# A change to a kernel

A Trainium2 kernel in raw Bass. Each change is traced through the code before it is run; then its result is given, and at the end why.

## The inputs

From the reference program:

~~~python
D_MODEL = 1024
BATCH = 1
SEQ = 256
DEPTH = 2
CTX_LEN = 256
GRID_W = 64
HEAD_DIM = 64
D_CONV = 256
CONV_W = 3
H_NA = 6
WIN_R_MAX = 8
WIN_C = 16
H_Q = 6
H_KV = 2
WINDOW = 128
BLK_Q = 128
ROPE_BASE = 10000.0
D_NA = H_NA * HEAD_DIM
D_SW = H_Q * HEAD_DIM
D_KV = H_KV * HEAD_DIM
D_MIX = D_CONV + D_NA + D_SW
N_BRANCH = 3
IN_COLS = 3 * D_CONV + 3 * D_NA + D_SW + 2 * D_KV + N_BRANCH * D_MODEL
N_GROUPS = 4
EXP_PER_GROUP = 8
N_EXPERTS = N_GROUPS * EXP_PER_GROUP
TOP_K = 2
D_EXPERT = 256
MOE_BLK = 256
EPS = 1e-6
NEG_INF = -1e30
kernel_name = "hybrid_conv_natten_swa_hmoe_dit"
_drawn_inputs = setup_inputs
def setup_inputs(seed: int = 0) -> dict:
    key = jax.random.key(seed)
    ks = jax.random.split(key, 26)
    f32 = jnp.float32
    def nrm(k, shape, scale):
        return jax.random.normal(k, shape, f32) * scale
    w_branch = jnp.concatenate([
        nrm(ks[12], (DEPTH, D_CONV, D_MODEL), D_CONV ** -0.5),
        nrm(ks[13], (DEPTH, D_NA, D_MODEL), D_NA ** -0.5),
        nrm(ks[14], (DEPTH, D_SW, D_MODEL), D_SW ** -0.5)], axis=1)
    return {
        "x": nrm(ks[0], (BATCH, SEQ, D_MODEL), 1.0),
        "c": nrm(ks[1], (BATCH, D_MODEL), 1.0),
        "ctx": nrm(ks[2], (BATCH, CTX_LEN, D_MODEL), 1.0),
        "c_ctx": nrm(ks[3], (D_MODEL,), 1.0),
        "w_mod": nrm(ks[4], (DEPTH, D_MODEL, 6 * D_MODEL), 0.5 * D_MODEL ** -0.5),
        "b_mod": nrm(ks[5], (DEPTH, 6 * D_MODEL), 0.02),
        "g_attn": 1.0 + nrm(ks[6], (DEPTH, D_MODEL), 0.05),
        "g_ffn": 1.0 + nrm(ks[7], (DEPTH, D_MODEL), 0.05),
        "w_in": nrm(ks[8], (DEPTH, D_MODEL, IN_COLS), D_MODEL ** -0.5),
        "conv_w": nrm(ks[9], (DEPTH, CONV_W, D_CONV), CONV_W ** -0.5),
        "rpb": nrm(ks[10], (DEPTH, H_NA, 2 * WIN_R_MAX - 1, 2 * WIN_C - 1), 0.1),
        "sinks": nrm(ks[11], (DEPTH, H_Q), 0.5),
        "w_branch": w_branch,
        "w_o": nrm(ks[15], (DEPTH, D_MODEL, D_MODEL), D_MODEL ** -0.5),
        "w_rg": nrm(ks[16], (DEPTH, D_MODEL, N_GROUPS), D_MODEL ** -0.5),
        "b_rg": nrm(ks[17], (DEPTH, N_GROUPS), 0.01),
        "w_re": nrm(ks[18], (DEPTH, D_MODEL, N_EXPERTS), D_MODEL ** -0.5),
        "b_re": nrm(ks[19], (DEPTH, N_EXPERTS), 0.01),
        "w_e_gate": nrm(ks[20], (DEPTH, N_EXPERTS, D_MODEL, D_EXPERT), D_MODEL ** -0.5),
        "w_e_up": nrm(ks[21], (DEPTH, N_EXPERTS, D_MODEL, D_EXPERT), D_MODEL ** -0.5),
        "w_e_down": nrm(ks[22], (DEPTH, N_EXPERTS, D_EXPERT, D_MODEL), D_EXPERT ** -0.5),
        "g_final": 1.0 + nrm(ks[23], (D_MODEL,), 0.05),
    }
def setup_inputs(seed=0):
    import zlib
    import numpy as np
    out = dict(_drawn_inputs(seed))
    spreads = {}
    factors = {'rpb': 23.741, 'sinks': 40.637, 'b_rg': 28.707, 'b_re': 7.946}
    for name, (base, spread) in spreads.items():
        noise = np.random.default_rng([zlib.crc32(name.encode()), seed]).standard_normal(out[name].shape)
        drawn = base * np.exp(spread * noise) if base else spread * noise
        out[name] = __import__('jax').numpy.asarray(drawn.astype(out[name].dtype))
    for name, factor in factors.items():
        out[name] = (out[name] * factor).astype(out[name].dtype)
    return out
~~~

## The kernel

This version passes the check below. Parts that the changes do not touch are left out, as marked.

~~~python
from contextlib import ExitStack
import numpy as np
import concourse.bass as bass
from concourse import mybir
P = 128
D = 1024
KD = D // P
SEQ, CTX, DEPTH = 256, 256, 2
NTOK = SEQ + CTX
GRID_W, HD, D_CONV, CONV_W = 64, 64, 256, 3
H_NA, WIN_R_MAX, WIN_C = 6, 8, 16
H_Q, H_KV, WINDOW = 6, 2, 128
# ... lines 13 to 19 left out
NG, EPG = 4, 8
NE = NG * EPG
NR = NG + NE
DE = 256
# ... lines 24 to 26 left out
RPB_R, RPB_C = 2 * WIN_R_MAX - 1, 2 * WIN_C - 1
ROWS = SEQ // GRID_W
# ... lines 29 to 37 stand in the diff
MAIN = NE * CAP
SPILL = [2 * NTOK // CAP, 2 * SEQ // CAP]
ROWS_D = MAIN + SPILL[0] * CAP
NBK = NTOK // CAP
# ... lines 42 to 44 left out
U32 = mybir.dt.uint32
ALU = mybir.AluOpType
# ... lines 47 to 53 stand in the diff
         "upper": (p[:, None] < p[None, :]).astype(np.float32)}
    rot = np.zeros((P, P))
# ... lines 56 to 72 left out
    kc = np.arange(GRID_W)[None]
    c["mask_na"] = np.where((kc >= start[:, None]) & (kc < start[:, None] + WIN_C), 0.0, NEG)
    k = np.arange(SEQ)[None]
# ... lines 76 to 81 stand in the diff
MOD_IN = [[(0, 2), (0, 4), (0, 3), (0, 5), (1, 1), (1, 0)], [(1, 2), (1, 4), (1, 3), (1, 5)]]
MODS = [(0, 1), (0, 0)] + MOD_IN[0] + MOD_IN[1]
# ... lines 84 to 111 left out
STREAM = weight_stream()
AT = {key: j for j, key in enumerate(STREAM)}
# ... lines 114 to 162 left out
QT = [4, 2]
QN = [q * P for q in QT]
QT0 = [0, 4]
# ... lines 166 to 171 left out
def lin(i, first, per):
    return first if i is None else i * per + first
def program(nc, t, out):
    ctx = ExitStack()
    with ctx:
        def sb(name, shape, dt=F32):
            return ctx.enter_context(nc.sbuf_tensor(name, shape, dt))
        def rounded(name, shape):
            with nc.sbuf_tensor(name + "_r", shape, F32R) as view:
                pass
# ... lines 182 to 188 stand in the diff
        for name, n in CONST_COLS.items():
            C[name] = consts[:, at:at + n]
            at += n
        ident = C["ident"]
        ring = sb("ring", [P, SLOTS, KD * CW])
        X = sb("X", [P, 4, D])
        h_hi = sb("h_hi", [P, KD, NTOK], F32R)
        h_lo = sb("h_lo", [P, KD, NTOK], F32R)
        w_hi = sb("w_hi", [P, AHEAD, KU, CW], F32R)
        w_lo = sb("w_lo", [P, AHEAD, KU, CW], F32R)
        arena_r, arena = rounded("arena", [P, 20, 512])
# ... lines 200 to 206 stand in the diff
        w_router = sb("w_router", [P, KD, NR])
        b_router = sb("b_router", [P, NR])
        sinks_bc = sb("sinks_bc", [P, H_Q])
# ... lines 210 to 219 left out
        slots_f = sb("slots_f", [P, 2, 4])
        slots_u = sb("slots_u", [P, 2, 4], U32)
# ... lines 222 to 225 left out
        def tile(n, k=1):
            return arena[:, n:n + k, :].rearrange("p a b -> p (a b)")
        vals = arena[:, 16:20, :]
        htok = arena[:, 12:20, :].rearrange("p (t a) b -> p t (a b)", a=2)
        mT = arena[:, 12:20, :]
        mod_scale = [tile(0, 2), tile(4, 2)]
# ... lines 232 to 239 stand in the diff
        spill_h = sb("spill_h", [P, 2, CAP])
        spill_gu = [att[:, KD * DE * b:KD * DE * (b + 1)] for b in range(2)]
        spill_d = arena[:, 16:20, :].rearrange("p a b -> p (a b)")
# ... lines 243 to 261 left out
        banks = ctx.enter_context(nc.psum_tensor("banks", [P, 8, 512], F32))
# ... lines 263 to 333 left out
        rank_done = sem("rank_done")
# ... lines 335 to 344 stand in the diff
        e_up_done = sem("e_up_done")
        silu_ready = sem("silu_ready")
        hid_ready = sem("hid_ready")
        hid_turned = sem("hid_turned")
        hidT_ready = sem("hidT_ready")
        down_done = sem("down_done")
        y_out = sem("y_out")
        y_stored = [sem(f"y_stored{b}") for b in range(2)]
        spill_dma = [sem(f"spill_dma{l}") for l in range(DEPTH)]
        spill_out = [sem(f"spill_out{l}") for l in range(DEPTH)]
        spill_step = [sem(f"spill_step{l}") for l in range(DEPTH)]
# ... lines 356 to 370 left out
        def landed(eng, key, i=None):
            j = AT[key]
            eng.wait_ge(loaded[j % SLOTS], lin(i, LOADED[j], 16 * 3 * UNROLL // SLOTS))
# ... lines 374 to 381 left out
        def mod_chunks(l, s):
# ... lines 383 to 389 stand in the diff
                return unit_done, UNIT_COUNT[u]
            if kind == "branch":
# ... lines 392 to 404 left out
        X_BANK, H_BANK, G_BANK, U_BANK, Y_BANK = 0, 2, 3, 7, 4
        def stores(n, b):
            return 16 * ((n - b + 1) // 2)
# ... lines 408 to 412 left out
        def small_loads(eng, l):
# ... lines 414 to 420 left out
            ):
                eng.dma_start(dst, src).then_inc(small_in[l], 16)
        def load_rev(eng, l, heads=range(H_NA)):
            for r in range(2):
                for h in heads:
                    off = ((l * H_NA + h) * RPB_R + 5 - r) * RPB_C - 48
                    src = bass.AP(t["rpb"].tensor, off, [[1, GRID_W], [RPB_C, 6], [1, GRID_W]])
                    dst = rev[r * GRID_W:(r + 1) * GRID_W, h * 384:(h + 1) * 384]
                    eng.dma_start(dst.rearrange("p (j c) -> p j c", j=6), src).then_inc(rev_in, 16)
# ... lines 430 to 434 left out
        def _(sp):
            def released(key, i=None):
                kind, l, c = key
                if kind == "mod":
                    return mod_done, 4 * MOD_AT[(l, c // 4)] + c % 4 + 1
# ... lines 440 to 446 stand in the diff
                if j >= SLOTS:
                    sp.wait_ge(*released(STREAM[j - SLOTS], i))
                done = loaded[j % SLOTS]
                if kind == "mod":
                    sec, j2 = divmod(c, 4)
                    src = t["w_mod"][l].rearrange("(p k) n -> p k n", k=KD)[:, 2 * j2:2 * j2 + 2, sec * D:(sec + 1) * D]
                    sp.dma_start(mod_chunk(STREAM[j]), src).then_inc(done, 16)
# ... lines 454 to 473 left out
                elif kind == "branch":
                    w = t["w_branch"][l][:, c * CW:(c + 1) * CW]
                    o2 = D_CONV + D_NA
                    sp.dma_start(dst[:, 0:5, :], w[0:o2].rearrange("(k p) n -> p k n", p=P)).then_inc(done, 16)
                    for g in range(2):
                        rows = w[o2 + g * 3 * HD:o2 + (g + 1) * 3 * HD]
                        sp.dma_start(dst[g * HD:(g + 1) * HD, 5:8, :],
                                     rows.rearrange("(t r) n -> r t n", r=HD)).then_inc(done, 16)
                elif kind == "wo":
                    src = t["w_o"][l].rearrange("(k p) n -> p k n", p=P)[:, :, c * CW:(c + 1) * CW]
                    sp.dma_start(dst, src).then_inc(done, 16)
                else:
                    name = {"eg": "w_e_gate", "eu": "w_e_up", "ed": "w_e_down"}[kind]
                    w = t[name][l, c] if e is None else t[name][l][bass.ds(e, 1)].rearrange("a r n -> (a r) n")
                    sp.dma_start(ring[:, j % SLOTS, :], w.rearrange("(p k) n -> p (k n)", p=P)).then_inc(done, 16)
            j = 0
            for l in range(DEPTH):
                first = AT[("eg", l, 6)]
                while j < first:
                    load(j)
                    j += 1
                    if j == SLOTS:
                        small_loads(sp, 0)
# ... lines 497 to 507 stand in the diff
                    j += 1
                sp.wait_ge(meta_ready, l + 1)
                n_spill = sp.value_load(meta[0:1, 0:1], min_val=0, max_val=SPILL[l])
                with sp.If(n_spill > 0):
# ... lines 512 to 518 stand in the diff
                                sp.dma_start(dst, w.rearrange("(p k) n -> p (k n)", p=P)).then_inc(spill_dma[l], 16)
# ... lines 520 to 523 left out
        def _(pool):
            seq = [0]
            def link(ins):
                seq[0] += 1
                ins.then_inc(pool_seq, 1)
                pool.wait_ge(pool_seq, seq[0])
# ... lines 530 to 535 left out
            def mod_bias():
                pool.memset(modr[:, :, :, :], 0.0).then_inc(bias_zero, 1)
                pool.wait_ge(bias_zero, 1)
                for l in range(DEPTH):
# ... lines 540 to 552 stand in the diff
                    mine, count = out_count(l, o)
# ... lines 554 to 563 left out
            def merge(l):
# ... lines 565 to 568 left out
                for k in range(KD):
                    pool.tensor_copy(y_hi[k][:, 0:n], arena[:, Y_TILE[k], 0:n]).then_inc(y_hi_ready, 1)
                for pair in range(4):
# ... lines 572 to 575 left out
                    for half in range(2):
# ... lines 577 to 579 left out
                        pool.tensor_tensor(m, m, sig[4 + half][:, 0:n], ALU.add).then_inc(m_ready, 1)
            def residual(l):
                for c in range(4):
                    for tt in range(QT[l]):
                        r = c * QT[l] + tt
# ... lines 585 to 599 stand in the diff
                pool.wait_ge(rows_done, l + 1)
                for tt in range(QT[l]):
                    for c in range(2):
                        pool.indirect_dma_start(
                            out=got[tt][c], out_offset=None, in_=yd,
                            in_offset=bass.IndirectOffsetOnAxis(ap=slots_u[:, c, tt:tt + 1], axis=0))\
                            .then_inc(got_in[tt], 16)
                for tt in range(QT[l]):
                    pool.wait_ge(y_gated, QT0[l] + tt + 1)
                    pool.tensor_tensor(X[:, tt, :], X[:, tt, :], got[tt][0], ALU.add).then_inc(x_moe, 1)
# ... lines 610 to 622 stand in the diff
            mm, turn = nc.tensor.matmul, nc.tensor.transpose
# ... lines 624 to 778 left out
            def merge(l):
# ... lines 780 to 783 left out
                def bank(pair, r):
# ... lines 785 to 835 left out
            def ranks(l):
# ... lines 837 to 841 left out
                for u in range(QT[l]):
                    ins = mm(banks[:, 1, 4 * NE:5 * NE], C["ones"], both[:, u, :], start=u == 0, stop=u == QT[l] - 1)
# ... lines 844 to 857 stand in the diff
                for k in range(2):
                    ins = turn(banks[:, H_BANK, k * P:k * P + n], hid[b][0:n, k::2], ident[0:n, 0:n])
# ... lines 860 to 867 left out
            def slot_of(key):
                return ring[:, AT[key] % SLOTS, :]
            def pair(kind, l, p, i):
# ... lines 871 to 926 stand in the diff
                pe.wait_ge(y_out, E0[l] + NPAIR)
                n_spill = pe.value_load(meta[0:1, 0:1], min_val=0, max_val=SPILL[l])
                with pe.If(n_spill > 0):
# ... lines 930 to 947 stand in the diff
                    for sec in (1, 0):
# ... lines 949 to 955 left out
                pe.wait_ge(upd_ready, 4 * (QT0[l] + QT[l]))
# ... lines 957 to 959 left out
                pe.wait_ge(slots_ready, l + 1)
# ... lines 961 to 965 left out
        def _(act):
            seq = [0]
            fn = nc.scalar.activation
            def link(ins):
                seq[0] += 1
                ins.then_inc(act_seq, 1)
                act.wait_ge(act_seq, seq[0])
# ... lines 973 to 991 left out
            def norm(m):
# ... lines 993 to 1017 left out
                if ffn:
                    act.wait_ge(small_in[l], SMALL)
                    act.wait_ge(*unit_read(UNIT0[("wo", l, 3)] + UNITS - 1))
                    fn(r_hi, w_router[:, :, :], ACT.Copy).then_inc(router_hi_ready, 1)
                for n, tt in enumerate(NORM_TILES[m]):
                    for half in range(2):
                        act.wait_ge(h_turned, 2 * (N0[m] + n) + half + 1)
                        fn(h_hi[:, 4 * half:4 * half + 4, tt * P:(tt + 1) * P],
                           banks[:, 2 * n + half, :].rearrange("p (k s) -> p k s", k=4), ACT.Copy).then_inc(h_hi_ready, 1)
            def split_w(key, q):
# ... lines 1028 to 1032 left out
                fn(w_hi[:, u % AHEAD, :, :], chunk(key)[:, q * KU:(q + 1) * KU, :], ACT.Copy).then_inc(w_hi_ready, 1)
            def project(l):
                split_ahead(split_w, None, ("in", l, 0))
                for ch in range(10):
                    split_ahead(split_w, ("in", l, ch), ("in", l, ch + 1) if ch < 9 else None)
                    for o, (what, c, arg) in enumerate(OUTS[l]):
                        if by_act(o) and c == ch:
                            act.wait_ge(proj_done, l * N_OUT + o + 1)
                            dst, n = out_place(l, what, c, arg)
# ... lines 1042 to 1049 stand in the diff
                        split_ahead(split_w, None, ("gate", l, 0))
                    if 0 <= s - 1 < n:
# ... lines 1052 to 1079 left out
            def gates(l):
# ... lines 1081 to 1086 left out
                for pair in range(4):
                    for r in range(6):
# ... lines 1089 to 1094 left out
                        fn(sig[r][:, 0:n], banks[:, (12 * pair + r) % 8, 0:n], ACT.Sigmoid).then_inc(sig_ready, 1)
                    if pair < 3:
                        split_ahead(split_w, ("branch", l, pair), AFTER[("branch", l, pair)])
                def merged_hi(q):
                    act.wait_ge(m_ready, 8 * l + q + 1)
                    fn(h_hi[:, q, 0:n], mT[:, q, 0:n], ACT.Copy).then_inc(m_hi_ready, 1)
# ... lines 1101 to 1108 left out
                    split_ahead(split_w, ("wo", l, c), ("wo", l, c + 1) if c < 3 else None)
            def route(l):
# ... lines 1111 to 1116 stand in the diff
                )):
                    act.wait_ge(router_exp_in, 2 * l + r + 1)
                    fn(dst, src, ACT.Exp).then_inc(router_exp, 1)
# ... lines 1120 to 1173 stand in the diff
                        load_rev(act, 1, range(2 * q, 2 * q + 2))
            def spill(l):
                act.wait_ge(meta_ready, l + 1)
                for b in range(2):
                    act.wait_ge(y_stored[b], stores(E0[l] + NPAIR, b))
# ... lines 1179 to 1199 stand in the diff
                act.nop().then_inc(rows_done, 1)
            def weigh(l, tt):
# ... lines 1202 to 1204 left out
                fn(got[tt][1], got[tt][1], ACT.Copy, scale=wts[:, 1, tt:tt + 1]).then_inc(y_weighted, 1)
# ... lines 1206 to 1228 left out
        def _(dve):
            v = nc.vector
            seq = [0]
            def link(ins):
                seq[0] += 1
                ins.then_inc(dve_seq, 1)
                dve.wait_ge(dve_seq, seq[0])
# ... lines 1236 to 1239 left out
            def mod_add(l, sec):
# ... lines 1241 to 1244 left out
                dst = modr[:, l, sec, :]
# ... lines 1246 to 1290 left out
            def project(l):
                split_ahead(split_w, None, ("in", l, 0))
                for ch in range(10):
                    split_ahead(split_w, ("in", l, ch), ("in", l, ch + 1) if ch < 9 else None)
                    for o, (what, c, arg) in enumerate(OUTS[l]):
                        if what != "bias" and c == ch and not by_act(o):
                            dve.wait_ge(proj_done, l * N_OUT + o + 1)
                            dst, n = out_place(l, what, c, arg)
                            v.tensor_copy(dst, banks[:, o % 8, 0:n]).then_inc(out_dve, 1)
# ... lines 1300 to 1306 left out
                for c in range(2):
# ... lines 1308 to 1311 left out
                    v.scalar_tensor_tensor(a[:, :, 0:255], z[:, :, 1:256], convw[:, c, 2:3], a[:, :, 0:255],
                                           ALU.mult, ALU.add).then_inc(conv_done, 1)
                for r, tn in enumerate((T_WQ, T_WQ + 1, T_WQ + 2, T_WK)):
                    x = arena[:, tn, 0:SEQ]
                    dve.wait_ge(rope_mm, 4 * l + r + 1)
                    link(v.tensor_tensor(rope_t[:, r, :], x, C["cos"], ALU.mult))
                    link(v.tensor_tensor(x, banks[:, 4 + r, 0:SEQ], C["sin"], ALU.mult))
# ... lines 1319 to 1326 stand in the diff
                        split_ahead(split_w, None, ("gate", l, 0))
                    if s < n:
# ... lines 1329 to 1333 left out
                        if not on_ctx:
                            dve.wait_ge(sc_lat_done, lat_steps(l, s))
                            for b in range(2):
                                if family == "na":
                                    add = strip[:, h, (2 - 2 * b) * GRID_W:(6 - 2 * b) * GRID_W]
                                else:
                                    add = C["mask_win"][:, b * SEQ:(b + 1) * SEQ]
# ... lines 1341 to 1442 left out
                link(v.tensor_tensor(oh, C["iota"][:, 0:NG].unsqueeze(1).to_broadcast([P, nt, NG]),
                                     rt[:, 0:nt].unsqueeze(2).to_broadcast([P, nt, NG]), ALU.is_equal))
# ... lines 1445 to 1458 left out
                    ins = v.tensor_tensor(pick[:, c, 0:nt, :], C["iota"].unsqueeze(1).to_broadcast([P, nt, NE]),
                                          ef[:, c, 0:nt].unsqueeze(2).to_broadcast([P, nt, NE]), ALU.is_equal)
# ... lines 1461 to 1465 left out
            def weights(l):
                nt = QT[l]
                dve.wait_ge(router_exp, 2 * l + 2)
                link(v.tensor_reduce(rt[:, 4:4 + nt], prod[:, 0, 0:nt, 0:8], AX.X, ALU.add))
                link(v.tensor_scalar(rt[:, 20:20 + nt], rt[:, 16:16 + nt], 1.0, None, ALU.add))
# ... lines 1471 to 1476 stand in the diff
                    link(v.tensor_tensor(prod[:, 0, 0:nt, :], pick[:, 0, 0:nt, :], table, ALU.mult))
                    link(v.tensor_tensor(prod[:, 1, 0:nt, :], pick[:, 1, 0:nt, :], table, ALU.mult))
                    link(v.tensor_reduce(dst, prod[:, :, 0:nt, :], AX.X, ALU.add))
# ... lines 1480 to 1496 left out
                link(v.tensor_tensor(alt, alt, C["slot0"], ALU.subtract))
                picked(s1, alt.unsqueeze(1).to_broadcast([P, nt, NE]))
                ge = rt[:, 56:56 + 2 * nt].rearrange("p (c t) -> p c t", c=2)
                link(v.tensor_scalar(ge, rr, float(CAP), None, ALU.is_ge))
                link(v.tensor_tensor(s1, s1, ge, ALU.mult))
# ... lines 1502 to 1507 stand in the diff
                for half in range(2):
# ... lines 1509 to 1513 left out
                    link(v.tensor_reduce(own[:, 1 + half * hb:1 + (half + 1) * hb], cc, AX.X, ALU.add))
# ... lines 1515 to 1572 stand in the diff
            def combine(l):
                dve.wait_ge(gate_f_ready, 2 if l == 0 else 3)
                dve.wait_ge(wts_ready, l + 1)
                for tt in range(QT[l]):
                    y0, y1 = got[tt]
                    dve.wait_ge(y_weighted, QT0[l] + tt + 1)
# ... lines 1579 to 1628 left out
~~~

## The check

Each version is built for the chip and then run in the instruction-level simulator with its race detector on. The run must end, and the outputs must be finite and agree with the reference within bounds. A version can fail by a data race, a semaphore race, a deadlock, NaN or inf, wrong values, a read of memory that it has not written, or a refusal by the build. The simulator fills memory that was never written with NaN and refuses most reads of bytes that still belong to an earlier tile.

## Change 1, to the kernel above

~~~diff
--- before.py
+++ after.py
@@ -29,9 +29,12 @@
 SCALE = HD ** -0.5
 CW = 256
 SLOTS = 6
-UNROLL = 4
 NPAIR = NE // 2
-LOOPED = (NPAIR - 6) // 2
+PPI = 4
+LOOPED = (NPAIR - 8) // PPI
+UNROLL = 2 * PPI
+TAIL = NPAIR - 6
+NQUAD = NPAIR // 2
 KU = 1
 AHEAD = 4
 CAP = 64
@@ -47,7 +50,7 @@
 ACT = mybir.ActivationFunctionType
 AX = mybir.AxisListType
 CONST_COLS = dict(ident=P, upper=P, ones=P, rot=P, flip=P, cos=SEQ, sin=SEQ, mask_na=GRID_W,
-                  mask_win=2 * SEQ, iota=NE, slot0=NE, thr=NBK - 1)
+                  mask_win=2 * SEQ, iota=NE, iota_q=SEQ, slot0=NE, thr=NBK - 1)
 def constants():
     p = np.arange(P)
     c = {"ident": np.eye(P), "ones": np.ones((P, P)),
@@ -76,6 +79,7 @@
     c["mask_win"] = np.concatenate(
         [np.where(np.abs(k - (b * P + p)[:, None]) <= WINDOW, 0.0, NEG) for b in range(2)], 1)
     c["iota"] = np.tile(np.arange(NE), (P, 1))
+    c["iota_q"] = np.tile(np.arange(SEQ), (P, 1))
     c["slot0"] = np.tile(np.arange(NE) * CAP, (P, 1))
     c["thr"] = np.tile(np.arange(1, NBK) * CAP, (P, 1))
     return np.concatenate([c[n].astype(np.float32) for n in CONST_COLS], axis=1)
@@ -182,7 +186,6 @@
             return view, sb(name, shape)
         def sem(name):
             return ctx.enter_context(nc.semaphore(name))
-        xd = nc.dram_tensor("dispatched", (ROWS_D, D), F32, kind="Internal").ap()
         yd = nc.dram_tensor("expert_rows", (ROWS_D, D), F32, kind="Internal").ap()
         consts = sb("consts", [P, sum(CONST_COLS.values())])
         at, C = 0, {}
@@ -200,7 +203,7 @@
         modr = sb("modr", [P, DEPTH, 6, CW])
         gate_t = sb("gate_t", [P, 2, D])
         strip_r, strip = rounded("strip", [P, H_NA, 6 * GRID_W])
-        att = sb("att", [P, 3 * 2 * 516 + 2048])
+        att_r, att = rounded("att", [P, 3 * 2 * 516 + 2048])
         cond = sb("cond", [P, 2, KD])
         cond_s = sb("cond_s", [P, 2, KD])
         cond32 = sb("cond32", [P, KD, 32])
@@ -232,8 +235,13 @@
         mod_shift = [tile(2, 2), tile(6, 2)]
         gate_bc = [gate_t[:, s, :] for s in range(2)]
         g_bc = tile(10, 2)
-        xe = [tile(8, 2), tile(14, 2)]
-        xeT = [tile(2 * b, 2).rearrange("p (k s) -> p k s", k=KD) for b in range(2)]
+        xeT = [tile(4 * b, 4).rearrange("p (k s) -> p k s", k=KD) for b in range(2)]
+        th_hi, th_lo = (h[:, :, :].rearrange("p k n -> p (k n)").rearrange("p (t d) -> p t d", t=4) for h in (h_hi, h_lo))
+        sel = [att_r[:, 1320 + 1024 * b:2344 + 1024 * b].rearrange("p (t s) -> p t s", t=4) for b in range(2)]
+        sel_one = att[:, 3368:4392].rearrange("p (t s) -> p t s", t=4)
+        sel_spill = arena_r[:, 8, 0:4 * CAP].rearrange("p (t s) -> p t s", t=4)
+        sel_spill_one = arena[:, 9, 0:4 * CAP].rearrange("p (t s) -> p t s", t=4)
+        sel_slot = sb("sel_slot", [P, 2, 4])
         act_g = [arena[:, 12 + b, 0:DE] for b in range(2)]
         hid = [arena[:, 12 + b, DE:2 * DE] for b in range(2)]
         y_sb = [tile(16, 2), tile(18, 2)]
@@ -335,10 +343,11 @@
         slots_ready = sem("slots_ready")
         meta_ready = sem("meta_ready")
         wts_ready = sem("wts_ready")
-        zero_ready = sem("zero_ready")
-        xd_zero = sem("xd_zero")
-        scattered = sem("scattered")
-        xe_in = [sem(f"xe_in{b}") for b in range(2)]
+        th_hi_ready = sem("th_hi_ready")
+        th_lo_ready = sem("th_lo_ready")
+        sel_slot_ready = sem("sel_slot_ready")
+        sel_one_ready = sem("sel_one_ready")
+        sel_ready = sem("sel_ready")
         xe_turned = sem("xe_turned")
         xeT_ready = sem("xeT_ready")
         e_gate_done = sem("e_gate_done")
@@ -383,7 +392,7 @@
             n = 4 * len(MOD_IN[l])
             return range(n * s // len(STEPS[l]), n * (s + 1) // len(STEPS[l]))
         E0 = [0, NPAIR]
-        ZEROED = 16 * (ROWS_D // P + (ROWS_D - MAIN) // P)
+        Q0 = [0, NQUAD]
         def unit_read(u):
             kind, l, c = SPLIT[u // UNITS]
             if counted(SPLIT[u // UNITS], u % UNITS):
@@ -440,7 +449,7 @@
                 if kind in ("in", "gate", "branch", "wo"):
                     return w_lo_ready, UNIT0[key] + UNITS
                 done = {"eg": e_gate_done, "eu": e_up_done, "ed": down_done}[kind]
-                return done, lin(i, E0[l] + c // 2 + 1, 2)
+                return done, lin(i, E0[l] + c // 2 + 1, PPI)
             def load(j, i=None, e=None):
                 kind, l, c = STREAM[j]
                 dst = chunk(STREAM[j])
@@ -497,11 +506,11 @@
                     if j == AT[("in", 0, 2)]:
                         load_rev(sp, 0)
                 with sp.Fori(0, LOOPED) as i:
-                    for u in range(2):
+                    for u in range(PPI):
                         for q, first in enumerate((6, 7, 6, 7, 4, 5)):
                             load(j, i, sp.snap(i * UNROLL + (2 * u + first)))
                             j += 1
-                j = AT[("eg", l, NE - 6)]
+                j = AT[("eg", l, 2 * TAIL + 2)]
                 last = AT[("ed", l, NE - 1)]
                 while j <= last:
                     load(j)
@@ -512,7 +521,7 @@
                     with sp.Fori(0, SPILL[l]) as b:
                         with sp.If(b < n_spill):
                             e = sp.value_load(meta[0:1, bass.ds(b + 1, 1)], min_val=0, max_val=NE - 1)
-                            sp.wait_ge(spill_step[l], b * 9 + 1)
+                            sp.wait_ge(spill_step[l], b * 12 + 1)
                             for dst, name in ((spill_gu[0], "w_e_gate"), (spill_gu[1], "w_e_up"),
                                               (spill_d, "w_e_down")):
                                 w = t[name][l][bass.ds(e, 1)].rearrange("a r n -> (a r) n")
@@ -540,13 +549,6 @@
                     for s in range(2):
                         src = t["b_mod"][l].rearrange("(a j n) -> j a n", a=6, j=4)
                         pool.dma_start(modr[s:P:32, l, :, :], src).then_inc(bias_in, 16)
-            def zero_rows():
-                zero = att[:, 0:D]
-                pool.memset(zero, 0.0).then_inc(zero_ready, 1)
-                pool.wait_ge(zero_ready, 1)
-                for dst, first in ((xd, 0), (yd, MAIN)):
-                    for r in range(first // P, ROWS_D // P):
-                        pool.dma_start(dst[r * P:(r + 1) * P, :], zero).then_inc(xd_zero, 16)
             def conv(l):
                 n = QN[l]
                 for o in (10, 11):
@@ -585,15 +587,12 @@
                         pool.wait_ge(upd_ready, 4 * QT0[l] + r + 1)
                         x = X[:, tt, c * CW:(c + 1) * CW]
                         pool.tensor_tensor(x, x, upd[r % 4], ALU.add).then_inc(x_attn, 1)
-            def scatter(l):
-                pool.wait_ge(slots_ready, l + 1)
-                if l == 0:
-                    pool.wait_ge(xd_zero, ZEROED)
+            def remainders(l):
                 for tt in range(QT[l]):
-                    for c in range(2):
-                        pool.indirect_dma_start(
-                            out=xd, out_offset=bass.IndirectOffsetOnAxis(ap=slots_u[:, c, tt:tt + 1], axis=0),
-                            in_=htok[:, tt, :], in_offset=None).then_inc(scattered, 16)
+                    pool.wait_ge(th_hi_ready, QT0[l] + tt + 1)
+                    h = htok[:, tt, :].rearrange("p (s k) -> p k s", k=KD)
+                    hi, lo = (x[:, tt, :].rearrange("p (k s) -> p k s", k=KD) for x in (th_hi, th_lo))
+                    pool.tensor_tensor(lo, h, hi.bitcast(F32), ALU.subtract).then_inc(th_lo_ready, 1)
             def combine(l):
                 for b in range(2):
                     pool.wait_ge(y_stored[b], stores(E0[l] + NPAIR, b))
@@ -610,13 +609,11 @@
             mod_bias()
             for l in range(DEPTH):
                 norm_tail(2 * l)
-                if l == 0:
-                    zero_rows()
                 conv(l)
                 merge(l)
                 residual(l)
                 norm_tail(2 * l + 1)
-                scatter(l)
+                remainders(l)
                 combine(l)
         @block.tensor
         def _(pe):
@@ -844,14 +841,16 @@
                 ins.then_inc(rank_done, 1)
             def hold():
                 pe.nop().then_inc(pe_held, 1)
-            def turn_x(b, n):
-                for k in range(KD):
-                    ins = turn(banks[:, X_BANK + k // 4, k % 4 * P:k % 4 * P + n], xe[b][0:n, k::KD], ident[0:n, 0:n])
+            def pick_x(l, picked, k, out):
+                for tt in range(QT[l]):
+                    for h in (th_hi, th_lo):
+                        ins = mm(out, h[:, tt, k * P:(k + 1) * P], picked[:, tt, :],
+                                 start=tt == 0 and h is th_hi, stop=tt == QT[l] - 1 and h is th_lo)
                 return ins
-            def widen(b, bank, ws):
+            def widen(x, bank, ws):
                 for k in range(KD):
                     for e, w in enumerate(ws):
-                        ins = mm(banks[e * CAP:(e + 1) * CAP, bank, 0:DE], xeT[b][:, k, e * CAP:(e + 1) * CAP],
+                        ins = mm(banks[e * CAP:(e + 1) * CAP, bank, 0:DE], x[:, k, e * CAP:(e + 1) * CAP],
                                  w[:, k * DE:(k + 1) * DE], start=k == 0, stop=k == KD - 1)
                 return ins
             def turn_hid(b, n):
@@ -871,56 +870,69 @@
                 for e in (2 * p, 2 * p + 1):
                     landed(pe, (kind, l, e), i)
                 return [slot_of((kind, l, e)) for e in (2 * p, 2 * p + 1)]
-            def step_x(l, p, i=None):
-                n = E0[l] + p
-                pe.wait_ge(xe_in[n % 2], lin(i, 16 * (n // 2 + 1), 16))
-                if n:
-                    pe.wait_ge(xeT_ready, lin(i, n, 2))
-                hold()
-                turn_x(n % 2, P).then_inc(xe_turned, 1)
+            def step_x(l, d, q, i=None):
+                n = Q0[l] + d
+                if q == 0:
+                    pe.wait_ge(sel_ready, lin(i, n + 1, PPI // 2))
+                if d == 0 and q == 0:
+                    pe.wait_ge(th_lo_ready, QT0[l] + QT[l])
+                if 4 * n + q >= 2:
+                    pe.wait_ge(xeT_ready, lin(i, 4 * n + q - 1, 2 * PPI))
+                for kk in range(2):
+                    ins = pick_x(l, sel[n % 2], 2 * q + kk, banks[:, X_BANK + q % 2, kk * SEQ:(kk + 1) * SEQ])
+                ins.then_inc(xe_turned, 1)
             def step_gu(l, p, i=None):
                 n = E0[l] + p
                 ws = pair("eg", l, p, i)
                 if n:
-                    pe.wait_ge(silu_ready, lin(i, n, 2))
-                pe.wait_ge(xeT_ready, lin(i, n + 1, 2))
-                widen(n % 2, G_BANK, ws).then_inc(e_gate_done, 1)
+                    pe.wait_ge(silu_ready, lin(i, n, PPI))
+                if p % 2 == 0:
+                    pe.wait_ge(xeT_ready, lin(i, 4 * (n // 2 + 1), 2 * PPI))
+                x = xeT[n // 2 % 2][:, :, p % 2 * P:(p % 2 + 1) * P]
+                widen(x, G_BANK, ws).then_inc(e_gate_done, 1)
                 ws = pair("eu", l, p, i)
                 if n:
-                    pe.wait_ge(hid_ready, lin(i, n, 2))
-                widen(n % 2, U_BANK, ws).then_inc(e_up_done, 1)
+                    pe.wait_ge(hid_ready, lin(i, n, PPI))
+                widen(x, U_BANK, ws).then_inc(e_up_done, 1)
             def step_h(l, p, i=None):
                 n = E0[l] + p
                 if n:
-                    pe.wait_ge(hidT_ready, lin(i, n, 2))
-                pe.wait_ge(hid_ready, lin(i, n + 1, 2))
+                    pe.wait_ge(hidT_ready, lin(i, n, PPI))
+                pe.wait_ge(hid_ready, lin(i, n + 1, PPI))
                 hold()
                 turn_hid(n % 2, P).then_inc(hid_turned, 1)
             def step_d(l, p, i=None):
                 n = E0[l] + p
                 ws = pair("ed", l, p, i)
                 if n:
-                    pe.wait_ge(y_out, lin(i, n, 2))
-                pe.wait_ge(hidT_ready, lin(i, n + 1, 2))
+                    pe.wait_ge(y_out, lin(i, n, PPI))
+                pe.wait_ge(hidT_ready, lin(i, n + 1, PPI))
                 down(hidT[n % 2], ws).then_inc(down_done, 1)
             def pair_step(l, p, i=None):
+                d = p // 2 + 1
+                ahead = p % 2 == 0 and d < NQUAD
                 step_h(l, p, i)
-                if p + 2 < NPAIR:
-                    step_x(l, p + 2, i)
+                if ahead:
+                    step_x(l, d, 0, i)
                 if p + 1 < NPAIR:
                     step_gu(l, p + 1, i)
+                if ahead:
+                    step_x(l, d, 1, i)
+                    step_x(l, d, 2, i)
                 step_d(l, p, i)
+                if ahead:
+                    step_x(l, d, 3, i)
             def experts(l):
                 pe.wait_ge(gate_f_ready, 2 if l == 0 else 3)
-                step_x(l, 0)
-                step_x(l, 1)
+                for q in range(4):
+                    step_x(l, 0, q)
                 step_gu(l, 0)
                 for p in range(2):
                     pair_step(l, p)
                 with pe.Fori(0, LOOPED) as i:
-                    for p in range(2, 4):
+                    for p in range(2, 2 + PPI):
                         pair_step(l, p, i)
-                for p in range(NPAIR - 4, NPAIR):
+                for p in range(TAIL, NPAIR):
                     pair_step(l, p)
             def spill(l):
                 pe.wait_ge(meta_ready, l + 1)
@@ -930,18 +942,21 @@
                     with pe.Fori(0, SPILL[l]) as b:
                         with pe.If(b < n_spill):
                             step = spill_step[l]
-                            pe.wait_ge(spill_dma[l], b * 64 + 64)
-                            hold()
-                            turn_x(0, CAP).then_inc(step, 1)
-                            pe.wait_ge(step, b * 9 + 3)
-                            widen(0, G_BANK, [spill_gu[0]])
-                            widen(0, U_BANK, [spill_gu[1]]).then_inc(step, 1)
-                            pe.wait_ge(step, b * 9 + 6)
+                            pe.wait_ge(step, b * 12 + 3)
+                            for k in range(KD):
+                                at = k % 4 * P
+                                ins = pick_x(l, sel_spill, k, banks[:, X_BANK + k // 4, at:at + CAP])
+                            ins.then_inc(step, 1)
+                            pe.wait_ge(step, b * 12 + 6)
+                            pe.wait_ge(spill_dma[l], b * 48 + 48)
+                            widen(xeT[0], G_BANK, [spill_gu[0]])
+                            widen(xeT[0], U_BANK, [spill_gu[1]]).then_inc(step, 1)
+                            pe.wait_ge(step, b * 12 + 9)
                             hold()
                             turn_hid(0, CAP).then_inc(step, 1)
-                            pe.wait_ge(step, b * 9 + 8)
+                            pe.wait_ge(step, b * 12 + 11)
                             down(spill_h, [spill_d]).then_inc(step, 1)
-                    pe.wait_ge(step, n_spill * 9 + 1)
+                    pe.wait_ge(step, n_spill * 12 + 1)
                     hold()
             for l in range(DEPTH):
                 if l == 0:
@@ -1042,8 +1057,6 @@
                             fn(dst, banks[:, o % 8, 0:n], ACT.Copy).then_inc(out_act, 1)
             def attention(l):
                 n = len(STEPS[l])
-                if l == 0:
-                    act.wait_ge(xd_zero, ZEROED)
                 for s in range(n + 3):
                     g = STEP0[l] + s
                     if s == n + 1:
@@ -1111,6 +1124,9 @@
                 nt = QT[l]
                 act.wait_ge(lgT_done, l + 1)
                 fn(lgT[:, 0:QN[l]], banks[0:NR, 2, 0:QN[l]], ACT.Copy).then_inc(lgT_out, 1)
+                for tt in range(nt):
+                    fn(th_hi[:, tt, :].rearrange("p (k s) -> p k s", k=KD),
+                       htok[:, tt, :].rearrange("p (s k) -> p k s", k=KD), ACT.Copy).then_inc(th_hi_ready, 1)
                 for r, (dst, src) in enumerate((
                     (prod[:, 0, 0:nt, 0:8], prod[:, 0, 0:nt, 0:8]),
                     (rt[:, 16:16 + nt], rt[:, 12:12 + nt]),
@@ -1120,54 +1136,40 @@
             def silu(l, p, i=None):
                 n = E0[l] + p
                 if n >= 2:
-                    act.wait_ge(hid_ready, lin(i, n - 1, 2))
-                act.wait_ge(e_gate_done, lin(i, n + 1, 2))
+                    act.wait_ge(hid_ready, lin(i, n - 1, PPI))
+                act.wait_ge(e_gate_done, lin(i, n + 1, PPI))
                 fn(act_g[n % 2], banks[:, G_BANK, 0:DE], ACT.Silu).then_inc(silu_ready, 1)
-            def load_x(l, p, i=None):
-                n = E0[l] + p
-                row = p * P if i is None else act.snap(i * (2 * P) + p * P)
-                act.dma_start(xe[n % 2], xd[bass.ds(row, P), :]).then_inc(xe_in[n % 2], 16)
             def store_y(l, p, i=None):
                 n = E0[l] + p
-                row = p * P if i is None else act.snap(i * (2 * P) + p * P)
+                row = p * P if i is None else act.snap(i * (PPI * P) + p * P)
                 b = n % 2
                 if n >= 2:
-                    act.wait_ge(y_stored[b], lin(i, stores(n, b), 16))
-                act.wait_ge(down_done, lin(i, n + 1, 2))
+                    act.wait_ge(y_stored[b], lin(i, stores(n, b), 16 * PPI // 2))
+                act.wait_ge(down_done, lin(i, n + 1, PPI))
                 fn(y_sb[b], banks[:, Y_BANK:Y_BANK + 2, :].rearrange("p a b -> p (a b)"), ACT.Copy).then_inc(y_out, 1)
-                act.wait_ge(y_out, lin(i, n + 1, 2))
+                act.wait_ge(y_out, lin(i, n + 1, PPI))
                 act.dma_start(yd[bass.ds(row, P), :], y_sb[b]).then_inc(y_stored[b], 16)
-                if p + 4 < NPAIR:
-                    act.wait_ge(xe_turned, lin(i, n + 3, 2))
-                    load_x(l, p + 4, i)
             def experts(l):
-                act.wait_ge(xd_zero, ZEROED)
-                act.wait_ge(scattered, 32 * (QT0[l] + QT[l]))
-                for p in range(2):
-                    load_x(l, p)
                 for s in range(2 - l):
                     unspread(gate_bc[s], l, 5, s).then_inc(gate_f_ready, 1)
                 if l == 0:
                     small_loads(act, 1)
-                for p in (2, 3):
-                    act.wait_ge(xe_turned, E0[l] + p - 1)
-                    load_x(l, p)
                 silu(l, 0)
                 for p in range(2):
                     silu(l, p + 1)
                     store_y(l, p)
                 with act.Fori(0, LOOPED) as i:
-                    for p in range(2, 4):
+                    for p in range(2, 2 + PPI):
                         silu(l, p + 1, i)
                         store_y(l, p, i)
-                for p in range(NPAIR - 4, NPAIR):
+                for p in range(TAIL, NPAIR):
                     if p + 1 < NPAIR:
                         silu(l, p + 1)
                     if p == NPAIR - 1:
                         act.wait_ge(scale_ready, SHIFTS[2 * (l + 1)])
                         load_g(2 * (l + 1))
                     store_y(l, p)
-                    if l == 0 and p < NPAIR - 1:
+                    if l == 0 and NPAIR - 4 <= p < NPAIR - 1:
                         q = p - (NPAIR - 4)
                         if q == 0:
                             act.wait_ge(s_dve, lat_steps(0, len(STEPS[0]) - 1))
@@ -1179,21 +1181,18 @@
                 n_spill = act.value_load(meta[0:1, 0:1], min_val=0, max_val=SPILL[l])
                 step = spill_step[l]
                 with act.If(n_spill > 0):
-                    act.wait_ge(xe_turned, E0[l] + NPAIR)
                     act.nop().then_inc(step, 1)
                     act.nop().then_inc(spill_out[l], 16)
                     with act.Fori(0, SPILL[l]) as b:
                         with act.If(b < n_spill):
                             row = act.snap(b * CAP + MAIN)
-                            act.wait_ge(step, b * 9 + 1)
-                            act.dma_start(xe[0][0:CAP, :], xd[bass.ds(row, CAP), :]).then_inc(spill_dma[l], 16)
-                            act.wait_ge(step, b * 9 + 4)
+                            act.wait_ge(step, b * 12 + 7)
                             fn(act_g[0][0:CAP, :], banks[0:CAP, G_BANK, 0:DE], ACT.Silu).then_inc(step, 1)
                             act.wait_ge(spill_out[l], b * 16 + 16)
-                            act.wait_ge(step, b * 9 + 9)
+                            act.wait_ge(step, b * 12 + 12)
                             fn(spill_y, banks[0:CAP, Y_BANK:Y_BANK + 2, :].rearrange("p a b -> p (a b)"), ACT.Copy)\
                                 .then_inc(step, 1)
-                            act.wait_ge(step, b * 9 + 10)
+                            act.wait_ge(step, b * 12 + 13)
                             act.dma_start(yd[bass.ds(row, CAP), :], spill_y).then_inc(spill_out[l], 16)
                     act.wait_ge(spill_out[l], n_spill * 16 + 16)
                     act.nop().then_inc(step, 1)
@@ -1319,8 +1318,6 @@
                     v.tensor_tensor(x, x, rope_t[:, r, :], ALU.add).then_inc(rope_done, 1)
             def attention(l):
                 n = len(STEPS[l])
-                if l == 0:
-                    dve.wait_ge(xd_zero, ZEROED)
                 for s in range(n + 2):
                     g = STEP0[l] + s
                     if s == n + 1:
@@ -1471,6 +1468,29 @@
                 link(v.tensor_tensor(rt[:, 24:24 + nt], rt[:, 20:20 + nt], rt[:, 4:4 + nt], ALU.mult))
                 link(v.reciprocal(wts[:, 0, 0:nt], rt[:, 24:24 + nt]))
                 v.tensor_tensor(wts[:, 1, 0:nt], wts[:, 0, 0:nt], rt[:, 16:16 + nt], ALU.mult).then_inc(wts_ready, 1)
+            def equal(l, one, n):
+                for tt in range(QT[l]):
+                    ins = v.tensor_scalar(one[:, tt, :], C["iota_q"][:, 0:n], sel_slot[:, 1, tt:tt + 1], None, ALU.is_equal)
+                return ins
+            def either(l, dst, one, n):
+                for tt in range(QT[l]):
+                    ins = v.scalar_tensor_tensor(dst[:, tt, :], C["iota_q"][:, 0:n], sel_slot[:, 0, tt:tt + 1], one[:, tt, :],
+                                                 ALU.is_equal, ALU.add)
+                return ins
+            def select(l, d, i=None):
+                n = Q0[l] + d
+                slots = sel_slot[:, :, 0:QT[l]]
+                if d == 0:
+                    ins = v.tensor_copy(slots, slots_f[:, :, 0:QT[l]])
+                else:
+                    ins = v.tensor_scalar(slots, slots, -float(SEQ), None, ALU.add)
+                ins.then_inc(sel_slot_ready, 1)
+                dve.wait_ge(sel_slot_ready, lin(i, n + 1, PPI // 2))
+                equal(l, sel_one, SEQ).then_inc(sel_one_ready, 1)
+                if n >= 2:
+                    dve.wait_ge(xe_turned, lin(i, 4 * (n - 1), 2 * PPI))
+                dve.wait_ge(sel_one_ready, lin(i, n + 1, PPI // 2))
+                either(l, sel[n % 2], sel_one, SEQ).then_inc(sel_ready, 1)
             def place(l):
                 nt = QT[l]
                 def picked(dst, table):
@@ -1502,6 +1522,7 @@
                 link(v.tensor_tensor(s0, s0, rr, ALU.add))
                 link(v.tensor_tensor(slots_f[:, :, 0:nt], s0, s1, ALU.add))
                 v.tensor_copy(slots_u[:, :, 0:nt], slots_f[:, :, 0:nt]).then_inc(slots_ready, 1)
+                select(l, 0)
                 nb = SPILL[0]
                 cmp = prod[0:1, :, :, :].rearrange("p a b c -> p (a b c)")
                 own = rank[0:1, :, :].rearrange("p a b -> p (a b)")
@@ -1515,58 +1536,72 @@
                 link(v.tensor_scalar(own[:, 1:1 + nb], own[:, 1:1 + nb], float(NE - 1), None, ALU.min))
                 link(v.tensor_copy(own[:, 0:1], xin[0:1, NE - 1:NE]))
                 v.tensor_copy(meta[:, :], own[:, 0:1 + nb]).then_inc(meta_ready, 1)
-            def take_xT(l, p, i=None):
-                n = E0[l] + p
-                if n >= 2:
-                    dve.wait_ge(e_up_done, lin(i, n - 1, 2))
-                dve.wait_ge(xe_turned, lin(i, n + 1, 2))
-                v.tensor_copy(xeT[n % 2], banks[:, X_BANK:X_BANK + 2, :].rearrange("p a (k s) -> p (a k) s", s=P))\
+            def take_xT(l, d, q, i=None):
+                n = Q0[l] + d
+                if q == 0 and n >= 2:
+                    dve.wait_ge(e_up_done, lin(i, 2 * n - 2, PPI))
+                dve.wait_ge(xe_turned, lin(i, 4 * n + q + 1, 2 * PPI))
+                v.tensor_copy(xeT[n % 2][:, 2 * q:2 * q + 2, :], banks[:, X_BANK + q % 2, :].rearrange("p (k s) -> p k s", k=2))\
                     .then_inc(xeT_ready, 1)
             def take_hid(l, p, i=None):
                 n = E0[l] + p
                 if n >= 2:
-                    dve.wait_ge(hid_turned, lin(i, n - 1, 2))
-                dve.wait_ge(silu_ready, lin(i, n + 1, 2))
-                dve.wait_ge(e_up_done, lin(i, n + 1, 2))
+                    dve.wait_ge(hid_turned, lin(i, n - 1, PPI))
+                dve.wait_ge(silu_ready, lin(i, n + 1, PPI))
+                dve.wait_ge(e_up_done, lin(i, n + 1, PPI))
                 v.tensor_tensor(hid[n % 2], act_g[n % 2], banks[:, U_BANK, 0:DE], ALU.mult).then_inc(hid_ready, 1)
             def take_hidT(l, p, i=None):
                 n = E0[l] + p
                 if n >= 2:
-                    dve.wait_ge(down_done, lin(i, n - 1, 2))
-                dve.wait_ge(hid_turned, lin(i, n + 1, 2))
+                    dve.wait_ge(down_done, lin(i, n - 1, PPI))
+                dve.wait_ge(hid_turned, lin(i, n + 1, PPI))
                 v.tensor_copy(hidT[n % 2][:, :, :], banks[:, H_BANK, 0:2 * P].rearrange("p (k s) -> p k s", k=2))\
                     .then_inc(hidT_ready, 1)
             def pair_step(l, p, i=None):
+                d = p // 2 + 1
+                ahead = p % 2 == 0 and d < NQUAD
                 take_hidT(l, p, i)
-                if p + 2 < NPAIR:
-                    take_xT(l, p + 2, i)
+                if ahead:
+                    take_xT(l, d, 0, i)
                 if p + 1 < NPAIR:
                     take_hid(l, p + 1, i)
+                if ahead:
+                    for q in (1, 2, 3):
+                        take_xT(l, d, q, i)
+                    if d + 1 < NQUAD:
+                        select(l, d + 1, i)
             def experts(l):
-                take_xT(l, 0)
-                take_xT(l, 1)
+                for q in range(4):
+                    take_xT(l, 0, q)
                 take_hid(l, 0)
                 for p in range(2):
                     pair_step(l, p)
                 with dve.Fori(0, LOOPED) as i:
-                    for p in range(2, 4):
+                    for p in range(2, 2 + PPI):
                         pair_step(l, p, i)
-                for p in range(NPAIR - 4, NPAIR):
+                for p in range(TAIL, NPAIR):
                     pair_step(l, p)
             def spill(l):
                 n_spill = dve.value_load(meta[0:1, 0:1], min_val=0, max_val=SPILL[l])
                 step = spill_step[l]
+                slots = sel_slot[:, :, 0:QT[l]]
+                link(v.tensor_scalar(slots, slots_f[:, :, 0:QT[l]], -float(MAIN), None, ALU.add))
                 with dve.If(n_spill > 0):
                     with dve.Fori(0, SPILL[l]) as b:
                         with dve.If(b < n_spill):
-                            dve.wait_ge(step, b * 9 + 2)
+                            dve.wait_ge(step, b * 12 + 1)
+                            equal(l, sel_spill_one, CAP).then_inc(step, 1)
+                            dve.wait_ge(step, b * 12 + 2)
+                            either(l, sel_spill, sel_spill_one, CAP).then_inc(step, 1)
+                            dve.wait_ge(step, b * 12 + 4)
+                            v.tensor_scalar(slots, slots, -float(CAP), None, ALU.add).then_inc(step, 1)
                             v.tensor_copy(xeT[0][:, :, 0:CAP],
                                           banks[:, X_BANK:X_BANK + 2, :].rearrange("p a (k s) -> p (a k) s", s=P)[:, :, 0:CAP])\
                                 .then_inc(step, 1)
-                            dve.wait_ge(step, b * 9 + 5)
+                            dve.wait_ge(step, b * 12 + 8)
                             v.tensor_tensor(hid[0][0:CAP, :], act_g[0][0:CAP, :], banks[0:CAP, U_BANK, 0:DE], ALU.mult)\
                                 .then_inc(step, 1)
-                            dve.wait_ge(step, b * 9 + 7)
+                            dve.wait_ge(step, b * 12 + 10)
                             v.tensor_copy(spill_h[:, :, :],
                                           banks[:, H_BANK, 0:2 * P].rearrange("p (k s) -> p k s", k=2)[:, :, 0:CAP])\
                                 .then_inc(step, 1)
~~~

### Trace

1. The hunks in order.
   - Constants: `PPI = 4`, `LOOPED` = (16-8)/4 = 2, `UNROLL` = 8, `TAIL` = 10, `NQUAD` = 8. A table `iota_q` is added (1 KiB per partition).
   - `xd` goes. `att` gains an F32R view. `xeT` becomes two buffers in arena tiles 0-3 and 4-7. `th_hi` and `th_lo` overlay `h_hi` and `h_lo`. `sel` and `sel_one` lie in `att`, `sel_spill` in arena 8 and 9. `sel_slot` is a new tensor.
   - Semaphores: the zero, scatter and `xe_in` ones go; `th_*`, `sel_slot_ready`, `sel_one_ready` and `sel_ready` come.
   - SP: loop trips, restart index and spill step 12.
   - Pool: `zero_rows` and `scatter` go, `remainders` comes.
   - PE: `pick_x` replaces `turn_x`; `step_x` works on quads in banks 0 and 1.
   - ACT: `th_hi` copies, no `load_x`, new loop counts.
   - DVE: `select`, the quad form of `take_xT`, and spill selection.

2. Loop trips on SP. The loop loads `eg` 6..21 with `e = i*8 + 2u + first`, and the tail restarts at `eg` 2*10+2 = 22. Each iteration makes 24 loads over 6 slots, so each slot gains 4 * 16 = 64. `landed` adds 16*3*8//6 = 64 per trip. `released` adds `PPI` = 4 pairs per trip. The counts agree.

3. Is the feature order of the gathered rows right? `th_hi` at k*128+s holds `htok` column s*8+k. The product with `sel` puts feature s*8+k on partition s for slot n. Expert weights load as `"(p k) n -> p (k n)"`, so row p*8+k sits on partition p. They match. The lo part is `htok` minus the rounded hi, so their sum keeps the precision.

4. Are `th_hi` writes ordered after the router's reads of `h_hi`? ACT writes after `act.wait_ge(lgT_done, l + 1)`. Pool writes `th_lo` after `th_hi_ready`. PE takes `th_lo_ready` at `QT0[l] + QT[l]` on the first quad. `silu` first writes arena 12 after `e_gate_done`, which follows that wait, so the `htok` reads are over.

5. PSUM for `step_x`: part q uses bank q%2, as two column groups in turn. The wait `4*n + q - 1` on `xeT_ready` covers the copy of part index 4n+q-2, the previous user of that bank. For n=1, q=0 it asks 3, and parts 0..3 of quad 0 are copied beforehand. The second group's start clears bits and not data, as the Trainium skill's PSUM page states, so the first group's values stay.

6. Spill steps for one block: 1 at the start, `equal` 2, `either` 3, pick 4, `tensor_scalar` 5, copy 6, widen 7, silu 8, multiply 9, turn 10, copy 11, down 12, output 13 = 12(b+1)+1. `spill_dma` rises by 48 per block, and PE waits `b * 48 + 48`. Spill rows of `yd` that are read belong to blocks that were written, so dropping the zeroing of `yd` leaves no unwritten read there.

7. Who produces `sel` for each quad? PE asks, at q=0, `pe.wait_ge(sel_ready, lin(i, n + 1, PPI // 2))`. Quad d needs d+1 increments in layer 0. The increment is `either(l, sel[n % 2], sel_one, SEQ).then_inc(sel_ready, 1)`, one per `select` call. The calls in the diff are:
   - `select(l, 0)` in `place`, giving `sel_ready` = 1;
   - `select(l, d + 1, i)` in the DVE `pair_step`, under `ahead`, after the four `take_xT` of quad d.

   In `pair_step(l, 0)`, d = 0//2+1 = 1, so the first call there is `select(l, 2)`. At p=2, d=2 gives `select(l, 3)`. At p=12, d=7 makes no call. Is there a `select(l, 1)`? The new DVE `experts` starts with `take_xT(l, 0, q)` four times, then `take_hid(l, 0)`, then the pair steps. No line calls it. The left-out lines are unchanged from a kernel that has no `select`.

8. The consequence is followed on layer 0.
   - PE: `step_x(0, 0, 0..3)` passes with `sel_ready` = 1 and raises `xe_turned` to 4. `step_gu(0, 0)` runs, and `step_h(0, 0)` runs after `hid_ready` 1.
   - PE in `pair_step(0, 0)`: `ahead` is true (p=0, d=1 < 8), so `step_x(0, 1, 0)` waits for `sel_ready` >= 2.
   - DVE in `pair_step(0, 0)`: `take_hidT` completes, then `take_xT(0, 1, 0)` waits for `xe_turned` >= 4*1+0+1 = 5.
   - `xe_turned` 5 comes only from the PE instruction behind that wait. `sel_ready` 2 comes only from a DVE `select` placed after this `take_xT`. Each engine waits on the other.

9. Could anything else raise the counts? `sel_ready` and `xe_turned` have no other incrementer in the printed lines. Pool waits for `y_stored`. ACT has run `silu(0, 0)` and waits in `silu(0, 1)` for `e_gate_done` 2, which is behind PE's stop. A second sign: `select(l, 2)` would wait for `sel_slot_ready` >= 3 when only its second increment has been made. It would also subtract 256 only once for quad 2. Neither is reached.

10. Build refusal before the run: `bitcast(F32)`, F32R destinations on DVE and Pool, and [P,1] scalars from `sel_slot` all sit in SBUF at legal offsets. Added space is about 1 KiB, and the printed lines give no total. Nothing there points to a refusal.

11. Weighing: the layout, banks, loop counts and spill steps trace cleanly. The missing selection of quad 1 stops PE at `sel_ready` 2 and DVE at `xe_turned` 5, on every schedule and for any input, in the first expert pair of layer 0. No data race or wrong value shows before it. The forecast is a deadlock.

Verdict before the run: it deadlocks (chance of passing: 3 in 100).

### Result

The version deadlocked.

~~~text
DeadlockException: Deadlock detected!
simulate(): machine quiescent with 8 timeline(s) still parked — deadlock:
  Core 0: PE waits for DVE, DVE waits for PE.
  The program has branches, so an instruction said to be still to come may never run.
  Core 0: PE is stuck at I-4253 (EventSemaphore, just before kernel.py:847): sel_ready (Sem185) is 1 and must be >= 2. DVE I-12432 (TensorScalarPtr, kernel.py:1477) would add 1, but comes 15 instructions after I-12411, where DVE is stuck; 8 more instructions would add to it.
  Core 0: DVE is stuck at I-12411 (TensorCopy, kernel.py:1544): xe_turned (Sem186) is 4 and must be >= 5. PE I-4269 (Matmult, kernel.py:847) would add 1, but comes 16 instructions after I-4253, where PE is stuck; 43 more instructions would add to it.
  Core 0: PL is stuck at I-1007 (EventSemaphore, just before kernel.py:602): y_stored0 (Sem196) is 0 and must be >= 128. ACT I-9882 (DMACopy, kernel.py:1151) would add 16, but comes 2 instructions after I-9878, where ACT is stuck; 11 more instructions would add to it.
  Core 0: SP is stuck at I-223 (DMACopy, kernel.py:497): e_gate_done (Sem188) is 1 and must be >= 2. PE I-4288 (Matmult, kernel.py:853) would add 1, but comes 33 instructions after I-4253, where PE is stuck; 22 more instructions would add to it.
  Core 0: ACT is stuck at I-9878 (Activation, kernel.py:1141): e_gate_done (Sem188) is 1 and must be >= 2. PE I-4288 (Matmult, kernel.py:853) would add 1, but comes 33 instructions after I-4253, where PE is stuck; 22
~~~

## Trying a fix

Steps 7 and 8 found it: no `select(l, 1)` exists, so PE stays at `sel_ready` 1 of 2 and DVE at `xe_turned` 4 of 5. The repair supplies it in DVE `experts` after quad 0's copies, whose waits prove the first selection finished reading `sel_slot`.

~~~diff
--- before.py
+++ after.py
@@ -1574,4 +1574,5 @@
                 for q in range(4):
                     take_xT(l, 0, q)
+                select(l, 1)
                 take_hid(l, 0)
                 for p in range(2):
~~~

Quad 1 now raises `sel_ready` to 2 before DVE waits for `xe_turned` 5, and each layer makes eight selections, which also fits the offset and the counts of quads 2 to 7. In layer 1 the new call waits for `xe_turned` 32, which layer 0 supplies. The main risk is a fault hidden so far: `xeT` now also covers arena tiles 4 to 7, whose other users are partly left out, and the spill path has not run. A pass is the likelier outcome. Chance of passing: 77 in 100.

The patched version passed the check.

The run confirms that building quad 1's selection lets both layers finish with right values; the patched version was not run on a chip. It cures the fault and gives up nothing that the change set out to do. In this place the selection comes after quad 0's four copies. Straight after `select(l, 0)` in `place` the call would also need a wait or an explicit drain, since nothing there proves that the first selection finished reading `sel_slot`. The pass does not show whether the spill branch was taken.

## Why change 1 failed

The rule comes from the code and the message: a wait whose only remaining increments lie behind it in a cycle of waits never ends. Before the change no `sel` existed: ACT loaded `xe` for pairs 0 to 3 ahead of the loop, and `store_y` loaded pair p + 4, so every index had a producer. A chip would very likely hang too (not run); the Trainium skill's page on debugging hangs names unsatisfiable semaphore waits as a cause.

The trace in hindsight. Step 7 decided it by listing the `select` calls, and step 8 followed both engines to the counts where they stop. Step 9's account of ACT, waiting for `e_gate_done` 2, is also in the message.

Step 7 relied on left-out lines having no `select`. The patched version, which adds only that call, passes, and this bears the reading out. Step 6's claim that dropping the zeroing of `yd` "leaves no unwritten read there" could not be tested by the first run, which stopped in the first pair; the patched version ran to the end without the zeroing, so the claim holds for the checked inputs. The build-refusal doubt of step 10 is settled: the version was built. The loop counts of step 2 and the feature order of step 3 agree with the pass as well; the spill counts of step 6 are tested only if a spill block was taken, which the result does not show.

To carry over. When a change makes one engine prepare inputs some steps ahead of another, list every producer call, from the prologue through the loop and the tail, and match it to each index the consumer waits for; here a set-up that prepares only index 0 and pair steps whose first call prepares index 2 leave index 1 unmade.
